# A change to a kernel

A Trainium2 kernel in raw Bass. Each change is traced through the code before it is run; then its result is given, and at the end why.

## The inputs

From the reference program:

~~~python
D_MODEL = 1024
BATCH = 1
SEQ = 256
DEPTH = 2
ATT_Q_HEADS = 8
ATT_KV_HEADS = 2
ATT_HEAD_DIM = 64
WINDOW = 128
ATT_BLOCK = 128
REL_BUCKETS = 32
REL_MAX_DIST = 128
HG_HEADS = 4
HG_DK = 128
HG_DV = 128
HG_CHUNK = 16
ATT_Q_W = ATT_Q_HEADS * ATT_HEAD_DIM
ATT_KV_W = ATT_KV_HEADS * ATT_HEAD_DIM
HG_K_W = HG_HEADS * HG_DK
HG_V_W = HG_HEADS * HG_DV
IN_SPLITS = (ATT_Q_W, ATT_KV_W, ATT_KV_W, HG_K_W, HG_K_W, HG_V_W, HG_V_W, D_MODEL, D_MODEL)
IN_WIDTH = sum(IN_SPLITS)
FFN_DENSE = 2816
N_EXPERTS = 8
TOP_K = 2
FFN_EXPERT = 3584
N_DENSE = (DEPTH + 1) // 2
N_MOE = DEPTH // 2
PLE_DIM = 256
EPS = 1e-6
kernel_name = 'hybrid_swa_hgrn2_moe_ple_trunk'
_drawn_inputs = setup_inputs
def setup_inputs(seed: int = 0) -> dict:
    key = jax.random.key(seed)
    ks = jax.random.split(key, 24)
    f32 = jnp.float32
    nrm = lambda k, shp, s: jax.random.normal(k, shp, f32) * s
    return {
        'x': nrm(ks[0], (BATCH, SEQ, D_MODEL), 1.0),
        'p': nrm(ks[1], (DEPTH, BATCH, SEQ, PLE_DIM), 1.0),
        'w_in': nrm(ks[2], (DEPTH, D_MODEL, IN_WIDTH), D_MODEL ** -0.5),
        'sinks': nrm(ks[3], (DEPTH, ATT_Q_HEADS), 0.5),
        'rel_bias': nrm(ks[4], (REL_BUCKETS, ATT_Q_HEADS), 0.5),
        'lb_logits': nrm(ks[5], (DEPTH, HG_K_W), 1.0),
        'hgrn_norm': 1.0 + nrm(ks[6], (DEPTH, HG_DV), 0.01),
        'w_branch_a': nrm(ks[7], (DEPTH, ATT_Q_W, D_MODEL), ATT_Q_W ** -0.5),
        'w_branch_b': nrm(ks[8], (DEPTH, HG_V_W, D_MODEL), HG_V_W ** -0.5),
        'w_out': nrm(ks[9], (DEPTH, D_MODEL, D_MODEL), D_MODEL ** -0.5),
        'norm_mix': 1.0 + nrm(ks[10], (DEPTH, D_MODEL), 0.01),
        'norm_ffn': 1.0 + nrm(ks[11], (DEPTH, D_MODEL), 0.01),
        'norm_ple': 1.0 + nrm(ks[12], (DEPTH, D_MODEL), 0.01),
        'dense_w1': nrm(ks[13], (N_DENSE, D_MODEL, FFN_DENSE), D_MODEL ** -0.5),
        'dense_w3': nrm(ks[14], (N_DENSE, D_MODEL, FFN_DENSE), D_MODEL ** -0.5),
        'dense_w2': nrm(ks[15], (N_DENSE, FFN_DENSE, D_MODEL), FFN_DENSE ** -0.5),
        'router_w': nrm(ks[16], (N_MOE, D_MODEL, N_EXPERTS), D_MODEL ** -0.5),
        'moe_w1': nrm(ks[17], (N_MOE, N_EXPERTS, D_MODEL, FFN_EXPERT), D_MODEL ** -0.5),
        'moe_w3': nrm(ks[18], (N_MOE, N_EXPERTS, D_MODEL, FFN_EXPERT), D_MODEL ** -0.5),
        'moe_w2': nrm(ks[19], (N_MOE, N_EXPERTS, FFN_EXPERT, D_MODEL), FFN_EXPERT ** -0.5),
        'ple_proj': nrm(ks[20], (DEPTH, PLE_DIM, D_MODEL), PLE_DIM ** -0.5),
        'ple_gate': nrm(ks[21], (DEPTH, D_MODEL, D_MODEL), D_MODEL ** -0.5),
        'final_norm': 1.0 + nrm(ks[22], (D_MODEL,), 0.01),
    }
def setup_inputs(seed=0):
    import zlib
    import numpy as np
    out = dict(_drawn_inputs(seed))
    spreads = {}
    factors = {'sinks': 12.106,
     'hgrn_norm': 15.551,
     'norm_mix': 2.757,
     'norm_ple': 55.888,
     'final_norm': 31.791,
     'norm_ffn': 8.0}
    for name, (base, spread) in spreads.items():
        noise = np.random.default_rng([zlib.crc32(name.encode()), seed]).standard_normal(out[name].shape)
        drawn = base * np.exp(spread * noise) if base else spread * noise
        out[name] = __import__('jax').numpy.asarray(drawn.astype(out[name].dtype))
    for name, factor in factors.items():
        out[name] = (out[name] * factor).astype(out[name].dtype)
    return out
~~~

## The kernel

This version passes the check below. Parts that the changes do not touch are left out, as marked.

~~~python
from contextlib import ExitStack
import numpy as np
import concourse.bass as bass
from concourse import mybir
F32 = mybir.dt.float32
F32R = mybir.dt.float32r
I32 = mybir.dt.int32
U32 = mybir.dt.uint32
ALU = mybir.AluOpType
ACT = mybir.ActivationFunctionType
AX = mybir.AxisListType
P = 128
D = 1024
DT = D // P
S = 256
TT = S // P
DEPTH = 2
QH, KVH, HD = 8, 2, 64
GROUP = QH // KVH
BUCKETS = 32
MAX_DIST = 128
HH = 4
# ... lines 23 to 28 left out
PLE = 256
KP = PLE // P
# ... lines 31 to 35 left out
CHUNK_N = 2048
HALF = CHUNK_N // 2
RAW = 6
SPLIT = 3
G_MIX, G_FFN, G_PLE, G_HN, LB, OMLB = 0, 8, 16, 24, 25, 29
PCOLS = 33
VROWS = 25
R_LB = DEPTH * VROWS
R_FIN = R_LB + DEPTH * HH
# ... lines 45 to 53 stand in the diff
X_ORDER = (["ssq"] + ["sc"] * 8 + ["p"] * 8 + ["kt", "st"] + ["o", "pt", "pt", "pv"] * 4 + ["osq"] * 2 + ["ssq"] * 2)
X_DRAIN = "".join("D" if k in ("p", "sc", "pv") else "A" for k in X_ORDER)
NX = len(X_ORDER)
XA, XD = X_DRAIN.count("A"), X_DRAIN.count("D")
X_FFN, X_PLE = NX - 2, NX - 1
RING, X_RING = 3, 5
X_BANKS, P_BANKS = (1, 2, 4, 5), (6, 0)
def nth(kind, n):
    return [i for i, k in enumerate(X_ORDER) if k == kind][n]
def mixer_steps():
    s = [("hf", h) for h in range(4)] + [("hq", h) for h in range(4)] + [("gates", 0)]
    s += [("hi", i) for i in range(4)] + [("scan", 0)] + [("aq", i) for i in range(4)] + [("decay", 0)]
    s += [("ak", 0), ("av", 0), ("av", 1), ("swap", 0)]
    s += [("sc", h) for h in range(8)] + [("softmax", 0)] + [("p", i) for i in range(4)]
    s += [("hg", 0), ("p", 4), ("p", 5), ("hg", 1), ("probs", 0), ("p", 6), ("p", 7), ("hg", 2), ("kt", 0), ("hg", 3)]
    s += [("ga", 0), ("st", 0), ("ga", 1)]
# ... lines 70 to 77 stand in the diff
        s += [("wo", d)] * (d < DT) + [("ssq", d - 2)] * (d >= 2)
    return s
STEPS = mixer_steps()
# ... lines 81 to 87 left out
MIXER = []
for first_col, unit, n in ((O_HF, U_HF, 2), (O_HQ, U_HQ, 2), (O_HI, U_HI, 2), (O_AQ, U_AQ, 2), (O_AK, U_AV, 1),
                           (O_HG, U_HG, 2), (O_GA, U_GA, 4), (O_GB, U_GB, 4)):
    MIXER += [("in", first_col + 256 * i, 256, unit + 2 * i + 1) for i in range(n)]
K_YA = len(MIXER)
MIXER += [("wa", 512 * i, 512, U_YA + 4 * i + 3) for i in range(2)]
K_YB = len(MIXER)
# ... lines 95 to 101 stand in the diff
assert all(n % SPLIT == 0 and 2 * n % RAW == 0 for n in (NM, ND, NX_E, NP))
LAYER_CHUNKS = NM + ND + NP
K_DENSE, K_EMBED = NM, NM + ND
K_EXPERTS = LAYER_CHUNKS + NM
EMBED_STEP = LAYER_CHUNKS + NE * NX_E - ND
# ... lines 107 to 114 stand in the diff
    with ctx:
        def sb(name, shape, dt=F32):
            return ctx.enter_context(nc.sbuf_tensor(name, shape, dt))
        def sem(name):
            return ctx.enter_context(nc.semaphore(name))
        bias_rows_dram = nc.dram_tensor("bias_rows_dram", (QH, P, 384), F32, kind="Internal").ap()
# ... lines 121 to 123 left out
        hT = sb("hT", [P, DT, S])
        u_hi = sb("u_hi", [P, DT, S], F32R)
# ... lines 126 to 129 left out
        before = consts_sb[:, C_LT:C_LT + P]
# ... lines 131 to 138 left out
        gain = sb("gain", [P, PCOLS])
# ... lines 140 to 142 left out
        p_T = sb("p_T", [P, DEPTH, KP, S])
# ... lines 144 to 147 left out
        gA = sb("gA", [P, DT, S])
        gB = sb("gB", [P, DT, S])
# ... lines 150 to 163 left out
        hG = msb("hG", [P, HH, S])
# ... lines 165 to 172 left out
        aK = msb("aK", [P, KVH, S])
# ... lines 174 to 185 left out
        act_hi = sb("act_hi", [P, 2, 2, S], F32R)
        act_lo = sb("act_lo", [P, 2, 2, S], F32R)
        gate_cols = sb("gate_cols", [P, TT, P])
# ... lines 189 to 194 stand in the diff
        slot_act = sb("slot_act", [P, 2, 2 * P])
        y_tok = sb("y_tok", [P, D])
        comb = sb("comb", [P, S])
        sel_slot = sb("sel_slot", [P, TT, CAP])
        gate_slot = sb("gate_slot", [P, TT, CAP])
        x_in, out_rows = (g[:].rearrange("p d s -> p (d s)").rearrange("p (t n) -> p t n", t=TT) for g in (gB, gA))
        p_in = hG[:].rearrange("p d s -> p (d s)").rearrange("p (l t n) -> p l t n", l=DEPTH, t=TT)
        onehot = sc[0:BUCKETS, 0, :]
        bias_out = sc[0:QH, 1, :]
        rel_sb = sc[0:BUCKETS, 2, 0:QH]
# ... lines 205 to 210 left out
        bank = [ctx.enter_context(nc.psum_tensor(f"bank{i}", [P, 512], F32)) for i in range(8)]
        raw_loaded = [sem(f"raw_loaded{i}") for i in range(RAW)]
        hi_done, lo_done = sem("hi_done"), sem("lo_done")
        consts_in, vec_in, x_loaded, small_in, p_loaded, sc_in = (
            sem(n) for n in ("consts_in", "vec_in", "x_loaded", "small_in", "p_loaded", "sc_in"))
        setup_pe, setup_dve, lb_exp, bias_row_ready, bias_rows_out, bias_in, set_const = (
            sem(n) for n in ("setup_pe", "setup_dve", "lb_exp", "bias_row_ready", "bias_rows_out", "bias_in", "set_const"))
        h_ready, h_ffn = sem("h_ready"), sem("h_ffn")
        sq_ready, rms_ready, u_ready = sem("sq_ready"), sem("rms_ready"), sem("u_ready")
        u_normed, u_hi_ready = sem("u_normed"), sem("u_hi_ready")
        branch_hi, branch_ready, merge_hi, merge_ready = (
            sem(n) for n in ("branch_hi", "branch_ready", "merge_hi", "merge_ready"))
        unit_done, unit_act, unit_dve = sem("unit_done"), sem("unit_act"), sem("unit_dve")
        aux_done, aux_act, aux_dve = sem("aux_done"), sem("aux_act"), sem("aux_dve")
# ... lines 225 to 231 stand in the diff
        d_result = sem("d_result")
        act_turned, starts_ready = sem("act_turned"), sem("starts_ready")
        p_hi_ready, p_split = sem("p_hi_ready"), sem("p_split")
        r_pe, r_act, r_dve, route_ready = sem("r_pe"), sem("r_act"), sem("r_dve"), sem("route_ready")
        slots_ready, gathered, us_copied, us_hi_ready, us_ready = (
            sem(n) for n in ("slots_ready", "gathered", "us_copied", "us_hi_ready", "us_ready"))
        y_act, y_dve, comb_tr, comb_ready, comb_done = (
            sem(n) for n in ("y_act", "y_dve", "comb_tr", "comb_ready", "comb_done"))
        fin_ready, fin_tr, row_ready, out_done = sem("fin_ready"), sem("fin_tr"), sem("row_ready"), sem("out_done")
        def wview(n, tiles, cols):
            return [w[:, n % SPLIT, 0:tiles * cols].rearrange("p (k n) -> p k n", k=tiles) for w in (w_hi, w_lo)]
        def columns(w, c0, n):
            return [part[:, :, c0:c0 + n] for part in w]
        def await_chunk(eng, n, turns):
            eng.wait_ge(lo_done, 2 * (n + 1) + RAW * turns)
# ... lines 247 to 256 left out
        def await_unit_read(eng, u, l):
            if UNITS[u] == "A":
                eng.wait_ge(unit_act, UA * l + UNITS[:u + 1].count("A"))
            else:
                eng.wait_ge(unit_dve, UD * l + UNITS[:u + 1].count("D"))
# ... lines 262 to 269 left out
        def ubank(u):
            return bank[u % RING]
# ... lines 272 to 307 left out
        mixer_turns = lambda l: LAYER_CHUNKS // SPLIT * l
        embed_turns = lambda l: EMBED_STEP // SPLIT * l
        @block.tensor
        def _(pe):
            mm = nc.tensor.matmul
# ... lines 313 to 323 left out
            def transpose(dst, a, parts=P):
                return nc.tensor.transpose(dst, a, consts_sb[0:parts, C_ID:C_ID + parts])
            def sum_of_squares(norm, unit, l, k):
                if k == 0:
                    await_aux_free(pe, unit, l)
                pe.wait_ge(sq_ready, 24 * l + 8 * norm + k + 1)
# ... lines 330 to 332 left out
            def unit_product(n, l, stationary, moving, tiles, await_k=None):
                await_unit_free(pe, n, l)
                product(ubank(n)[:, 0:S], stationary, moving, tiles, await_k).then_inc(unit_done, 1)
            def await_u(norm, l):
                def wait(k):
                    if k % 2 == 0:
                        pe.wait_ge(u_ready, 12 * l + 4 * norm + k // 2 + 1)
# ... lines 340 to 342 left out
            transpose(bank[0][:, 0:NVEC], vec_rows[0:NVEC, :], NVEC).then_inc(setup_pe, 1)
            pe.wait_ge(x_loaded, 16)
            for j in range(DT // 2):
                for k in (2 * j, 2 * j + 1):
# ... lines 347 to 362 stand in the diff
                    if stage in ("hf", "hq", "aq", "hg", "ga", "gb"):
                        c = {"hf": K_HF, "hq": K_HQ, "aq": K_AQ, "hg": K_HG, "ga": K_GA, "gb": K_GB}[stage] + i // 2
                        await_chunk(pe, c, mixer_turns(l))
                        unit_product(UNIT_OF[stage] + i, l, columns(wview(c, DT, 256), (i % 2) * P, P), stream, DT,
                                     await_k=await_u(0, l) if stage == "hf" and i == 0 else None)
                    elif stage == "hi":
                        half, t = i // 2, i % 2
                        await_chunk(pe, K_HI + half, mixer_turns(l))
                        unit_product(U_HI + i, l, columns(stream, t * P, P), wview(K_HI + half, DT, 256), DT)
                    elif stage == "ak":
                        await_chunk(pe, K_AK, mixer_turns(l))
# ... lines 374 to 376 left out
                    elif stage == "swap":
                        await_unit_read(pe, U_AK, l)
                        await_unit_free(pe, U_SW, l)
# ... lines 380 to 469 left out
            def swiglu_all(order, n0, turns, pairs0, used, act_ready, result=None):
                last_pair = len(order) // 3 - 1
                for i, (m, j) in enumerate(order):
# ... lines 473 to 490 left out
                    else:
                        if m == "w1" and j >= 2:
                            pe.wait_ge(act_ready, pairs0 + j - 1)
                        w = wview(n0 + i, DT, 2 * P)
                        for a in range(2):
# ... lines 496 to 503 stand in the diff
                    for a in range(2):
                        last = transpose(bank[j % 2][:, a * P:(a + 1) * P], slot_act[:, j % 2, a * P:(a + 1) * P])
                    last.then_inc(act_turned, 1)
                pe.wait_ge(us_ready, e + 1)
                for i, (m, j) in enumerate(EXPERT):
# ... lines 509 to 511 left out
                    await_chunk(pe, n, NX_E // SPLIT * e)
# ... lines 513 to 548 left out
            def gather():
                for d in range(DT):
                    for t in range(TT):
                        last = mm(bank[4 + d // 4][:, (d % 4) * CAP:(d % 4 + 1) * CAP], u_tok[:, t, d * P:(d + 1) * P],
                                  sel_slot[:, t, :], start=(t == 0), stop=(t == TT - 1))
# ... lines 554 to 560 stand in the diff
                           stop=(k == DT - 1))
                transpose(bank[0][:, 0:P], gB[:, 0, 0:P]).then_inc(r_pe, 1)
                for t in range(TT):
# ... lines 564 to 573 left out
                mm(bank[5][:, 16:24], ones, picked[:, 1, :], start=False, stop=True).then_inc(r_pe, 1)
# ... lines 575 to 584 left out
                with pe.Else():
                    with pe.Fori(0, NE) as e:
                        pe.wait_ge(h_ffn, 4 * e + 4)
                        pe.wait_ge(slots_ready, e + 1)
                        for t in range(TT):
                            last = mm(bank[0][:, t * P:(t + 1) * P], gate_cols[:, t, :], ident, start=True, stop=True)
                        last.then_inc(gathered, 1)
                        pe.wait_ge(us_copied, e + 1)
# ... lines 593 to 617 stand in the diff
                    sum_of_squares(3, 0, l, k)
            for k in range(DT):
                pe.wait_ge(fin_ready, k + 1)
                for t in range(TT):
                    last = transpose(bank[4 + 2 * t + k // 4 if t == 0 else 6 + k // 4][:, (k % 4) * P:(k % 4 + 1) * P],
                                     gB[:, k, t * P:(t + 1) * P])
            last.then_inc(fin_tr, 1)
        @block.scalar
        def _(act):
            fn = nc.scalar.activation
            act.dma_start(vec_rows[0:NVEC, :], vectors).then_inc(vec_in, 16)
            act.dma_start(x_in, x.rearrange("(t p) n -> p t n", p=P)).then_inc(x_loaded, 16)
            act.dma_start(onehot, buckets).then_inc(sc_in, 16)
            act.dma_start(rel_sb, rel_bias).then_inc(sc_in, 16)
            act.dma_start(mask_row, outside).then_inc(sc_in, 16)
            act.dma_start(p_in, p.rearrange("l (t p) n -> p l t n", p=P)).then_inc(p_loaded, 16)
# ... lines 634 to 637 left out
            act.wait_ge(setup_dve, 1)
            fn(lbt[:, 0:2, :], lbt[:, 0:2, :], ACT.Exp).then_inc(lb_exp, 1)
            def rms(unit, l):
                act.wait_ge(aux_done, NX * l + unit + 1)
                fn(rstd[:], ssq_bank(unit)[:, 0:S], ACT.Ln, scale=1.0 / D, bias=eps[:]).then_inc(aux_act, 1)
                act.drain()
                fn(rstd[:], rstd[:], ACT.Exp, scale=-0.5).then_inc(rms_ready, 1)
            def square(k0, n=1):
                fn(gA[:, k0:k0 + n, :], hT[:, k0:k0 + n, :], ACT.Square).then_inc(sq_ready, n)
            def split_hi(n, turns, size=HALF):
                for half in range(2):
                    raw, hi, _ = half_views(n, half, size)
# ... lines 650 to 659 stand in the diff
                act.wait_ge(aux_done, NX * l + u + 1)
# ... lines 661 to 669 stand in the diff
                        unit_wait(U_HF + i, l)
                        fn(hF[:, i, :], ubank(U_HF + i)[:, 0:S], ACT.Sigmoid).then_inc(unit_act, 1)
                    elif stage == "gates":
                        act.wait_ge(f_ready, l + 1)
                        fn(hF[:], hF[:], ACT.Ln).then_inc(logf_ready, 1)
                    elif stage == "scan":
                        act.wait_ge(scan_ready, l + 1)
                        fn(hE[:], hA[:], ACT.Exp).then_inc(exp_ready, 1)
                        fn(hKi[:], hA[:], ACT.Exp, scale=-1.0).then_inc(exp_ready, 1)
                        act.wait_ge(diff_ready, l + 1)
                        fn(hF[:], hF[:], ACT.Exp).then_inc(exp_ready, 1)
                    elif stage == "aq":
                        unit_wait(U_AQ + i, l)
                        fn(aQ[:, i, :], ubank(U_AQ + i)[:, 0:S], ACT.Copy, scale=HD ** -0.5).then_inc(unit_act, 1)
                    elif stage in ("kt", "st"):
                        u = nth(stage, 0)
                        aux_wait(u, l)
                        fn(kend if stage == "kt" else state[:], xbank(u)[:], ACT.Copy).then_inc(aux_act, 1)
                    elif stage == "softmax":
                        act.wait_ge(max_ready, l + 1)
                        for b in range(2):
                            for h in range(QH):
                                s = sc[:, h, 0:P] if b == 0 else sc[:, h, P:P + S]
                                j = b * QH + h
                                fn(s, s, ACT.Exp, bias=smax[:, 1, j:j + 1], accum_out=smax[:, 2, j:j + 1])
# ... lines 695 to 701 stand in the diff
                        fn(dst[:, i, :], ubank(u)[:, 0:S], ACT.Sigmoid).then_inc(unit_act, 1)
                    elif stage == "pt":
                        u = nth("pt", i)
# ... lines 705 to 707 left out
                        fn(pT[:, i % 2, :], xbank(u)[:, 0:384], ACT.Copy).then_inc(aux_act, 1)
                    elif stage == "o":
                        u = nth("o", i)
                        aux_wait(u, l)
                        fn(hK[:, i, :], xbank(u)[:, 0:S], ACT.Square).then_inc(osq_ready, 1)
                        fn(hO[:, i, :], xbank(u)[:, 0:S], ACT.Copy).then_inc(aux_act, 1)
                    elif stage == "osq":
                        u = nth("osq", i)
                        aux_wait(u, l)
                        r = hE[:, 2 * i:2 * i + 2, :].rearrange("p h s -> p (h s)")
# ... lines 718 to 723 stand in the diff
                    elif stage == "branch":
                        if i == 0:
                            await_aux_read(act, nth("pv", 3), l)
                            fn(br_hi[:, 0:4, :], aO[:], ACT.Copy).then_inc(branch_hi, 1)
                        else:
                            act.wait_ge(yb_ready, l + 1)
                            fn(br_hi[:, 4:8, :], hO[:], ACT.Copy).then_inc(branch_hi, 1)
                    elif stage == "merge":
                        unit_wait(U_YB + 2 * i + 1, l)
                        act.wait_ge(merged, 8 * l + 2 * i + 2)
                        fn(u_hi[:, 2 * i:2 * i + 2, :], gA[:, 2 * i:2 * i + 2, :], ACT.Copy).then_inc(merge_hi, 1)
            def swiglu_all(order, n0, turns, pairs0, chunks0, used, silu_sem, mul_sem, hi_sem, act_ready, result=None):
# ... lines 736 to 771 left out
            def moe():
                for t in range(TT):
                    for half in range(2):
                        act.wait_ge(r_pe, 2 + 2 * t + half)
                        fn(u_tok[:, t, 512 * half:512 * half + 512], bank[2 * t + half][:], ACT.Copy).then_inc(r_act, 1)
                act.wait_ge(r_dve, 2)
                fn(ex, ex, ACT.Exp).then_inc(r_act, 1)
                act.wait_ge(route_ready, 1)
                fullest = act.value_load(flag[0:1, 0:1], min_val=0, max_val=S)
                with act.If(fullest <= CAP):
                    act.wait_ge(us_copied, 1)
                    fn(us_hi[:], us[:], ACT.Copy).then_inc(us_hi_ready, 1)
                    fn(y_tok[:, 0:512], consts_sb[:, 0:512], ACT.Copy, scale=0.0).then_inc(y_act, 1)
                    with act.Fori(0, NE) as e:
                        expert(e)
                with act.Else():
                    with act.Fori(0, NE) as e:
                        swiglu_all(EXPERT, K_EXPERTS, NX_E // SPLIT * e, PE_ * e, NX_E * e, m_used, m_silu, m_mul, m_hi, m_act)
                act.drain()
            for q in range(4):
                act.wait_ge(h_ready, 2 * q + 2)
                square(2 * q, 2)
# ... lines 794 to 806 stand in the diff
                    moe()
# ... lines 808 to 830 stand in the diff
        @block.gpsimd
        def _(pool):
            pool.memset(eps[:], EPS).then_inc(set_const, 1)
# ... lines 834 to 837 left out
            pool.dma_start(bias_rows_dram, bias_out.unsqueeze(1).to_broadcast([QH, P, 384])).then_inc(bias_rows_out, 16)
# ... lines 839 to 841 left out
            with pool.Fori(0, DEPTH) as l:
                pool.wait_ge(consts_in, 16)
                pool.wait_ge(setup_pe, 4 + DT // 2)
                pool.wait_ge(h_ready, 8 * l + 8)
                starts = scan_mask.unsqueeze(1).to_broadcast([P, HH * NCH, CHUNK])
                pool.tensor_tensor(chunk_starts.rearrange("p (c t) -> p c t", t=CHUNK), starts, starts,
                                   ALU.mult).then_inc(starts_ready, 1)
                for g in range(LEVELS):
# ... lines 850 to 857 left out
                        factor = factor[:, :, 0:2]
                    for h in range(HH):
                        last = pool.tensor_tensor(k_level[g][:, h, :].rearrange("p (b t) -> p b t", t=size),
# ... lines 861 to 866 stand in the diff
            dve.wait_ge(setup_pe, 1)
            raw = bank[0]
            v.tensor_copy(params[:, :, 0:VROWS], raw[:, 0:R_LB].rearrange("p (l n) -> p l n", l=DEPTH))
            v.tensor_copy(fin_gain[:], raw[:, R_FIN:R_FIN + DT])
            v.tensor_copy(lbt[:, 0:2, :], raw[:, R_LB:R_FIN].rearrange("p (l n) -> p l n", l=DEPTH))
# ... lines 872 to 876 left out
            last.then_inc(setup_dve, 1)
            for j in range(DT // 2):
                dve.wait_ge(setup_pe, 2 + j)
                v.tensor_copy(hT[:, 2 * j:2 * j + 2, :], bank[X_BANKS[j]][:].rearrange("p (k s) -> p k s", k=2)).then_inc(h_ready, 2)
            dve.wait_ge(setup_pe, 2 + DT // 2)
            dve.wait_ge(sc_in, 48)
            v.tensor_tensor(bias_out, bank[7][0:QH, 0:384], mask_row, ALU.add).then_inc(bias_row_ready, 1)
# ... lines 884 to 903 left out
            def normed(norm, l, gains):
                def lo(j):
                    dve.wait_ge(u_hi_ready, 12 * l + 4 * norm + j + 1)
                    two = slice(2 * j, 2 * j + 2)
                    v.tensor_tensor(u_lo[:, two, :], gB[:, two, :], u_hi[:, two, :].bitcast(F32),
                                    ALU.subtract).then_inc(u_ready, 1)
                dve.wait_ge(rms_ready, 3 * l + norm + 1)
                for j in range(4):
                    norm_tile(2 * j, gains)
                    norm_tile(2 * j + 1, gains).then_inc(u_normed, 1)
                    if j:
                        lo(j - 1)
                lo(3)
            def split_lo(n, turns, size=HALF):
                for half in range(2):
                    raw, hi, lo = half_views(n, half, size)
                    dve.wait_ge(hi_done, 2 * n + half + 1 + RAW * turns)
                    v.tensor_tensor(lo, raw, hi.bitcast(F32), ALU.subtract).then_inc(lo_done, 1)
            def unit_wait(u, l):
                dve.wait_ge(unit_done, NU * l + u + 1)
            def aux_wait(u, l):
                dve.wait_ge(aux_done, NX * l + u + 1)
# ... lines 926 to 933 stand in the diff
                        unit_wait(U_HQ + i, l)
                        v.tensor_copy(hQ[:, i, :], ubank(U_HQ + i)[:, 0:S]).then_inc(unit_dve, 1)
                    elif stage == "gates":
                        await_unit_read(dve, U_HF + 3, l)
# ... lines 938 to 941 left out
                        v.tensor_scalar(hK[:], hF[:], -1.0, 1.0, ALU.mult, ALU.add).then_inc(f_ready, 1)
                    elif stage == "hi":
                        unit_wait(U_HI + i, l)
                        half, t = i // 2, i % 2
                        v.tensor_copy(hV[:, t, half * 256:half * 256 + 256], ubank(U_HI + i)[:, 0:S]).then_inc(unit_dve, 1)
                    elif stage == "scan":
                        dve.wait_ge(logf_ready, l + 1)
                        dve.wait_ge(starts_ready, l + 1)
                        v.tensor_tensor_scan(hA[:].rearrange("p h s -> p (h s)"), chunk_starts,
                                             hF[:].rearrange("p h s -> p (h s)"), 0.0, ALU.mult, ALU.add).then_inc(scan_ready, 1)
# ... lines 952 to 956 left out
                    elif stage == "decay":
# ... lines 958 to 972 left out
                        v.tensor_tensor(hQ[:], hQ[:], hE[:], ALU.mult).then_inc(hgrn_ready, 1)
                        for g in range(LEVELS):
                            dve.drain()
                            size = CHUNK << g
                            if g < 2:
                                out_, in_ = q_level[g][:].rearrange("p h s -> p (h s)"), (hQ if g == 0 else q_level[0])[:].rearrange("p h s -> p (h s)")
                                v.tensor_tensor(out_.rearrange("p (b t) -> p b t", t=size), in_.rearrange("p (b t) -> p b t", t=size),
                                                q_factor[g][:].unsqueeze(2).to_broadcast([P, HH * NCH >> g, size]),
                                                ALU.mult).then_inc(q_ready, 1)
                            else:
                                for h in range(HH):
                                    factor = q_factor[g][:, 4 * h + 2:4 * h + 4].unsqueeze(2).to_broadcast([P, 2, size])
                                    last = v.tensor_tensor(q_level[g][:, h, :].rearrange("p (b t) -> p b t", t=size),
# ... lines 986 to 995 stand in the diff
                    elif stage == "p":
                        h, part = i // 2, i % 2
                        u = nth("p", i)
# ... lines 999 to 1001 left out
                        if part == 0:
                            v.tensor_copy(rstd[:].rearrange("p (t n) -> p t n", t=TT), got[:, 0])
                            v.tensor_tensor(pm[:, h], got[:, 1], pair_masks[:, 0:1, :].to_broadcast([P, TT, P]),
                                            ALU.mult).then_inc(aux_dve, 1)
# ... lines 1006 to 1022 left out
                    elif stage == "softmax":
# ... lines 1024 to 1035 left out
                        v.tensor_copy(smax[:, 5, :], smax[:, 1, :]).then_inc(max_ready, 1)
                    elif stage == "probs":
                        dve.wait_ge(exp_done, l + 1)
# ... lines 1039 to 1041 left out
                        dve.drain()
                        v.tensor_tensor(sc[:, :, 0:P], sc[:, :, 0:P],
                                        smax[:, 4, 0:QH].unsqueeze(2).to_broadcast([P, QH, P]), ALU.mult)
# ... lines 1045 to 1053 stand in the diff
                        v.tensor_copy(aO[:, i, :], xbank(u)[:, 0:S]).then_inc(aux_dve, 1)
                    elif stage == "ynorm":
                        dve.wait_ge(orms_ready, 2 * l + 2)
                        v.tensor_tensor(hO[:], hO[:], hE[:], ALU.mult)
                        dve.drain()
                        v.scalar_tensor_tensor(hO[:], hO[:], gain[:, G_HN:G_HN + 1], hG[:], ALU.mult,
                                               ALU.mult).then_inc(yb_ready, 1)
                    elif stage == "ya":
                        await_unit_read(dve, U_GA + i, l)
                        unit_wait(U_YA + i, l)
                        v.tensor_tensor(gA[:, i, :], gA[:, i, :], ubank(U_YA + i)[:, 0:S], ALU.mult).then_inc(unit_dve, 1)
                    elif stage == "yb":
# ... lines 1066 to 1073 stand in the diff
                        v.tensor_tensor(br_lo[:, part, :], (aO if i == 0 else hO)[:], br_hi[:, part, :].bitcast(F32),
                                        ALU.subtract).then_inc(branch_ready, 1)
                    elif stage == "merge":
                        dve.wait_ge(merge_hi, 4 * l + i + 1)
                        part = slice(2 * i, 2 * i + 2)
                        v.tensor_tensor(u_lo[:, part, :], gA[:, part, :], u_hi[:, part, :].bitcast(F32),
                                        ALU.subtract).then_inc(merge_ready, 1)
                    elif stage == "wo":
                        unit_wait(U_WO + i, l)
                        v.tensor_tensor(hT[:, i, :], hT[:, i, :], ubank(U_WO + i)[:, 0:S], ALU.add).then_inc(unit_dve, 1)
            def swiglu_all(order, n0, turns, pairs0, chunks0, used, silu_sem, mul_sem, hi_sem, act_ready, by_gate, result=None):
                for i, (m, j) in enumerate(order):
# ... lines 1086 to 1089 left out
                    if m == "w3":
                        dve.wait_ge(used, chunks0 + i + 1)
# ... lines 1092 to 1230 left out
            with dve.Fori(0, DEPTH) as l:
                v.tensor_copy(gain[:], params[:, bass.ds(l, 1), :].rearrange("p a n -> p (a n)"))
                dve.drain()
                normed(0, l, gain[:, G_MIX:G_MIX + DT])
                split_lo(1, mixer_turns(l))
                split_lo(2, mixer_turns(l))
# ... lines 1237 to 1263 stand in the diff
            dve.wait_ge(fin_tr, 1)
            for t in range(TT):
                for half in range(2):
# ... lines 1267 to 1282 left out
def bias_tables():
# ... lines 1284 to 1290 left out
    onehot = ((np.arange(BUCKETS)[:, None] == bucket) & inside).astype(np.float32)
    outside = np.broadcast_to(np.where(inside, 0, NEG).astype(np.float32), (QH, 384))
    return onehot, np.ascontiguousarray(outside)
def kernel(**inputs):
# ... lines 1295 to 1302 left out
    onehot, outside = bias_tables()
# ... lines 1304 to 1317 left out
~~~

## The check

Each version is built for the chip and then run in the instruction-level simulator with its race detector on. The run must end, and the outputs must be finite and agree with the reference within bounds. A version can fail by a data race, a semaphore race, a deadlock, NaN or inf, wrong values, a read of memory that it has not written, or a refusal by the build. The simulator fills memory that was never written with NaN and refuses most reads of bytes that still belong to an earlier tile.

## Change 1, to the kernel above

~~~diff
--- before.py
+++ after.py
@@ -45,9 +45,9 @@
 NVEC = R_FIN + DT
 C_ID, C_ONE, C_LT, C_HM, C_PM, C_IO, C_SC, C_I8 = 0, 128, 256, 384, 512, 896, 1024, 1040
 C_N = 1048
-U_HF, U_HQ, U_HI, U_AQ, U_AK, U_AV, U_SW, U_HG, U_GA, U_GB, U_YA, U_YB, U_WO, U_PG, U_PP = (
+U_HF, U_HQ, U_HI, U_AQ, U_AK, U_AV, U_SW, U_HG, U_GA, U_GB, U_YA, U_YB, U_WO, U_PP, U_PG = (
     0, 4, 8, 12, 16, 17, 19, 20, 24, 32, 40, 48, 56, 64, 72)
-UNITS = "A" * 4 + "D" * 4 + "D" * 4 + "A" * 4 + "D" * 2 + "D" * 2 + "D" * 4 + "A" * 16 + "D" * 24 + "A" * 8 + "D" * 8
+UNITS = "A" * 4 + "D" * 8 + "A" * 4 + "A" + "D" * 2 + "A" + "A" * 4 + "A" * 16 + "D" * 24 + "A" * 8 + "A" * 8
 NU = len(UNITS)
 UA, UD = UNITS.count("A"), UNITS.count("D")
 X_SSQ = 0
@@ -70,8 +70,8 @@
     for i in range(4):
         s += [("o", i), ("ga", 2 * i + 2) if i < 3 else ("gb", 0), ("pt", 2 * i), ("pt", 2 * i + 1), ("pv", i)]
         s += [("ga", 2 * i + 3) if i < 3 else ("gb", 1)]
-    s += [("branch", 0), ("osq", 0), ("osq", 1), ("gb", 2), ("gb", 3), ("ynorm", 0), ("gb", 4), ("branch", 1)]
-    s += [("gb", 5), ("gb", 6), ("gb", 7)] + [("ya", d) for d in range(DT)]
+    s += [("osq", 0), ("gb", 2), ("osq", 1), ("gb", 3), ("branch", 0), ("gb", 4), ("ynorm", 0), ("gb", 5), ("gb", 6)]
+    s += [("branch", 1), ("gb", 7)] + [("ya", d) for d in range(DT)]
     for d in range(DT):
         s += [("yb", d)] + [("merge", d // 2)] * (d % 2)
     for d in range(DT + 2):
@@ -95,7 +95,7 @@
 MIXER += [("wb", 512 * i, 512, U_YB + 4 * i + 3) for i in range(2)]
 K_WO = len(MIXER)
 MIXER += [("wo", 256 * i, 256, U_WO + 2 * i + 1) for i in range(4)]
-EMBED = [("pg", 256 * i, 256, U_PG + 2 * i + 1) for i in range(4)] + [("pp", 512 * i, 512, U_PP + 4 * i + 3) for i in range(2)]
+EMBED = [("pp", 512 * i, 512, U_PP + 4 * i + 3) for i in range(2)] + [("pg", 256 * i, 256, U_PG + 2 * i + 1) for i in range(4)]
 K_HF, K_HQ, K_HI, K_AQ, K_AK, K_HG, K_GA, K_GB = (
     [c for m, c, _, _ in MIXER if m == "in"].index(o) for o in (O_HF, O_HQ, O_HI, O_AQ, O_AK, O_HG, O_GA, O_GB))
 NM, ND, NX_E, NP = len(MIXER), len(DENSE), len(EXPERT), len(EMBED)
@@ -107,8 +107,12 @@
 UNIT_OF = {"hf": U_HF, "hq": U_HQ, "hi": U_HI, "aq": U_AQ, "ak": U_AK, "av": U_AV, "swap": U_SW, "hg": U_HG,
            "ga": U_GA, "gb": U_GB, "ya": U_YA, "yb": U_YB, "wo": U_WO}
 LAST_OF = {unit: n for n, (_, _, _, unit) in enumerate(MIXER + EMBED)}
-def splits_after(stage, i):
-    return stage in UNIT_OF and UNIT_OF[stage] + i in LAST_OF and (stage, i) != ("wo", DT - 1)
+def chunk_used(stage, i):
+    if (stage, i) == ("merge", 3):
+        return LAST_OF[U_YB + 7]
+    if (stage, i) in (("wo", DT - 1), ("yb", DT - 1)):
+        return None
+    return LAST_OF.get(UNIT_OF[stage] + i) if stage in UNIT_OF else None
 def trunk(nc, x, p, w_in, sinks, rel_bias, vectors, w_branch_a, w_branch_b, w_out, dense_w1, dense_w3,
           dense_w2, router_w, moe_w1, moe_w3, moe_w2, ple_proj, ple_gate, consts, buckets, outside, out):
     ctx = ExitStack()
@@ -189,6 +193,7 @@
         gate_row = sb("gate_row", [P, S])
         p_hi = sb("p_hi", [P, KP, S], F32R)
         p_lo = sb("p_lo", [P, KP, S], F32R)
+        pp_out = sb("pp_out", [P, DT, S])
         us = sb("us", [P, DT, CAP])
         us_hi = sb("us_hi", [P, DT, CAP], F32R)
         us_lo = sb("us_lo", [P, DT, CAP], F32R)
@@ -225,7 +230,7 @@
         f_ready, logf_ready, scan_ready, exp_ready, diff_ready, hgrn_ready = (
             sem(n) for n in ("f_ready", "logf_ready", "scan_ready", "exp_ready", "diff_ready", "hgrn_ready"))
         pm_ready, factors_ready, q_ready, k_ready = sem("pm_ready"), sem("factors_ready"), sem("q_ready"), sem("k_ready")
-        gate_sig, max_ready, exp_done, prob_ready = sem("gate_sig"), sem("max_ready"), sem("exp_done"), sem("prob_ready")
+        max_ready, exp_done, prob_ready = sem("max_ready"), sem("exp_done"), sem("prob_ready")
         osq_ready, orms_ready, yb_ready, merged = sem("osq_ready"), sem("orms_ready"), sem("yb_ready"), sem("merged")
         d_used, d_silu, d_mul, d_hi, d_act = (sem(n) for n in ("d_used", "d_silu", "d_mul", "d_hi", "d_act"))
         m_used, m_silu, m_mul, m_hi, m_act = (sem(n) for n in ("m_used", "m_silu", "m_mul", "m_hi", "m_act"))
@@ -347,16 +352,6 @@
                     for t in range(TT):
                         c = (k % 2) * S + t * P
                         last = transpose(bank[X_BANKS[j]][:, c:c + P], x_in[:, t, k * P:(k + 1) * P])
-                last.then_inc(setup_pe, 1)
-            pe.wait_ge(sc_in, 48)
-            mm(bank[7][0:QH, 0:384], rel_sb, onehot, start=True, stop=True).then_inc(setup_pe, 1)
-            pe.wait_ge(p_loaded, 16)
-            pe.wait_ge(setup_dve, 1)
-            for l in range(DEPTH):
-                for k in range(KP):
-                    for t in range(TT):
-                        c = k * S + t * P
-                        last = transpose(bank[P_BANKS[l]][:, c:c + P], p_in[:, l, t, k * P:(k + 1) * P])
                 last.then_inc(setup_pe, 1)
             def mixer(l):
                 for stage, i in STEPS:
@@ -496,8 +491,15 @@
                             last = product(bank[2 * (j % 2) + (m == "w3")][:, a * S:(a + 1) * S], columns(w, a * P, P), stream, DT,
                                            await_k=await_u(1, 0) if result and i == 0 and a == 0 else None)
                     last.then_inc(used, 1)
+            def embed_input(units, l):
+                for i in units:
+                    c = K_EMBED + i // 4
+                    await_chunk(pe, c, embed_turns(l))
+                    pe.wait_ge(p_split, l + 1)
+                    unit_product(U_PP + i, l, columns(wview(c, KP, 512), (i % 4) * P, P), [p_hi, p_lo], KP)
             def dense(l):
                 swiglu_all(DENSE, K_DENSE, 0, 0, d_used, d_act, d_result)
+                embed_input(range(DT), l)
             def expert(e):
                 def turn_act(j):
                     pe.wait_ge(m_mul, PE_ * e + j + 3)
@@ -554,7 +556,7 @@
                     if d % 4 == 3:
                         last.then_inc(gathered, 1)
             def moe():
-                pe.wait_ge(u_ready, 20)
+                pe.wait_ge(u_normed, 20)
                 for t in range(TT):
                     for k in range(DT):
                         mm(bank[4][:, t * NE:(t + 1) * NE], gB[:, k, t * P:(t + 1) * P], rw[:, k, :], start=(k == 0),
@@ -593,25 +595,32 @@
                         swiglu_all(EXPERT, K_EXPERTS, NX_E // SPLIT * e, PE_ * e, m_used, m_act)
             for k in range(DT):
                 sum_of_squares(0, X_SSQ, 0, k)
+            pe.wait_ge(sc_in, 48)
+            mm(bank[7][0:QH, 0:384], rel_sb, onehot, start=True, stop=True).then_inc(setup_pe, 1)
+            pe.wait_ge(p_loaded, 16)
+            pe.wait_ge(setup_dve, 1)
+            for l in range(DEPTH):
+                for k in range(KP):
+                    for t in range(TT):
+                        c = k * S + t * P
+                        last = transpose(bank[P_BANKS[l]][:, c:c + P], p_in[:, l, t, k * P:(k + 1) * P])
+                last.then_inc(setup_pe, 1)
             with pe.Fori(0, DEPTH) as l:
                 mixer(l)
                 with pe.If(l < 1):
                     dense(l)
                 with pe.Else():
                     moe()
+                    embed_input(range(DT // 2), l)
                     for k in range(DT):
                         sum_of_squares(2, X_PLE, 1, k)
+                    embed_input(range(DT // 2, DT), l)
                     pe.drain()
                 for i in range(DT):
-                    c = K_EMBED + i // 2
+                    c = K_EMBED + 2 + i // 2
                     await_chunk(pe, c, embed_turns(l))
                     unit_product(U_PG + i, l, columns(wview(c, DT, 256), (i % 2) * P, P), stream, DT,
                                  await_k=await_u(2, l) if i == 0 else None)
-                for i in range(DT):
-                    c = K_EMBED + 4 + i // 4
-                    await_chunk(pe, c, embed_turns(l))
-                    pe.wait_ge(p_split, l + 1)
-                    unit_product(U_PP + i, l, columns(wview(c, KP, 512), (i % 4) * P, P), [p_hi, p_lo], KP)
                     if i >= 2:
                         sum_of_squares(3, 0, l, i - 2)
                 for k in (DT - 2, DT - 1):
@@ -650,10 +659,9 @@
                     i = 2 * n + half
                     act.wait_ge(raw_loaded[i % RAW], 16 * (i // RAW + 1) + 16 * turns)
                     fn(hi, raw, ACT.Copy).then_inc(hi_done, 1)
-            def u_parts(norm, l):
-                for j in range(4):
-                    act.wait_ge(u_normed, 12 * l + 4 * norm + j + 1)
-                    fn(u_hi[:, 2 * j:2 * j + 2, :], gB[:, 2 * j:2 * j + 2, :], ACT.Copy).then_inc(u_hi_ready, 1)
+            def u_part(norm, l, j):
+                act.wait_ge(u_normed, 12 * l + 4 * norm + j + 1)
+                fn(u_hi[:, 2 * j:2 * j + 2, :], gB[:, 2 * j:2 * j + 2, :], ACT.Copy).then_inc(u_hi_ready, 1)
             def unit_wait(u, l):
                 act.wait_ge(unit_done, NU * l + u + 1)
             def aux_wait(u, l):
@@ -661,9 +669,10 @@
             def mixer(l):
                 for stage, i in STEPS:
                     stage_work(stage, i, l)
-                    if splits_after(stage, i):
-                        unit_wait(UNIT_OF[stage] + i, l)
-                        split_hi(LAST_OF[UNIT_OF[stage] + i] + SPLIT, mixer_turns(l))
+                    used = chunk_used(stage, i)
+                    if used is not None:
+                        unit_wait(MIXER[used][3], l)
+                        split_hi(used + SPLIT, mixer_turns(l))
             def stage_work(stage, i, l):
                 if True:
                     if stage == "hf":
@@ -695,7 +704,7 @@
                         fn(smax[:, 3, :], smax[:, 3, :], ACT.Exp).then_inc(exp_done, 1)
                     elif stage == "hg":
                         unit_wait(U_HG + i, l)
-                        fn(hG[:, i, :], ubank(U_HG + i)[:, 0:S], ACT.Sigmoid).then_inc(gate_sig, 1)
+                        fn(hG[:, i, :], ubank(U_HG + i)[:, 0:S], ACT.Silu).then_inc(unit_act, 1)
                     elif stage in ("ga", "gb"):
                         u, dst = (U_GA + i, gA) if stage == "ga" else (U_GB + i, gB)
                         unit_wait(u, l)
@@ -718,6 +727,10 @@
                         fn(r, xbank(u)[:], ACT.Ln, scale=1.0 / P, bias=eps[:]).then_inc(aux_act, 1)
                         act.drain()
                         fn(r, r, ACT.Exp, scale=-0.5).then_inc(orms_ready, 1)
+                    elif stage in ("ak", "swap"):
+                        n = UNIT_OF[stage]
+                        unit_wait(n, l)
+                        fn(aK[:, int(stage == "swap"), :], ubank(n)[:, 0:S], ACT.Copy).then_inc(unit_act, 1)
                     elif stage == "wo":
                         await_unit_read(act, U_WO + i, l)
                         square(i)
@@ -794,13 +807,16 @@
             split_hi(0, 0)
             rms(X_SSQ, 0)
             with act.Fori(0, DEPTH) as l:
-                u_parts(0, l)
+                for j in range(4):
+                    u_part(0, l, j)
                 split_hi(1, mixer_turns(l))
                 split_hi(2, mixer_turns(l))
                 mixer(l)
                 rms(X_FFN, l)
-                u_parts(1, l)
+                for j in range(4):
+                    u_part(1, l, j)
                 split_hi(NM - 1 + SPLIT, mixer_turns(l))
+                fn(p_hi[:], p_T[:, bass.ds(l, 1)].rearrange("p a k s -> p (a k) s"), ACT.Copy).then_inc(p_hi_ready, 1)
                 with act.If(l < 1):
                     swiglu_all(DENSE, K_DENSE, 0, 0, 0, d_used, d_silu, d_mul, d_hi, d_act, d_result)
                 with act.Else():
@@ -808,23 +824,31 @@
                     for q in range(4):
                         act.wait_ge(h_ffn, 4 * NE + 4 + q + 1)
                         square(2 * q, 2)
-                rms(X_PLE, l)
-                u_parts(2, l)
                 with act.If(l < 1):
                     split_hi(K_DENSE + ND - 1 + SPLIT, 0)
-                fn(p_hi[:], p_T[:, bass.ds(l, 1)].rearrange("p a k s -> p (a k) s"), ACT.Copy).then_inc(p_hi_ready, 1)
+                for j in range(4):
+                    if j == 0:
+                        rms(X_PLE, l)
+                    u_part(2, l, j)
+                    for i in (2 * j, 2 * j + 1):
+                        unit_wait(U_PP + i, l)
+                        fn(pp_out[:, i, :], ubank(U_PP + i)[:, 0:S], ACT.Copy).then_inc(unit_act, 1)
+                for c in (0, 1):
+                    unit_wait(U_PP + 4 * c + 3, l)
+                    split_hi(K_EMBED + SPLIT + c, embed_turns(l))
                 for i in range(DT):
                     unit_wait(U_PG + i, l)
                     fn(gA[:, i, :], ubank(U_PG + i)[:, 0:S], ACT.Sigmoid).then_inc(unit_act, 1)
-                    c = LAST_OF.get(U_PG + i)
-                    if c is not None and c + SPLIT < NM + NP:
-                        split_hi(K_EMBED + c - NM + SPLIT, embed_turns(l), HALF if c - NM + SPLIT < 4 else HALF // 2)
+                    if i == 1:
+                        split_hi(K_EMBED + 5, embed_turns(l))
+                    if i >= 1:
+                        act.wait_ge(h_ready, 8 * l + 8 + i)
+                        square(i - 1)
+                act.wait_ge(h_ready, 8 * l + 8 + DT)
+                square(DT - 1)
+                rms(0, l + 1)
                 with act.If(l < 1):
                     split_hi(0, mixer_turns(1))
-                for i in range(DT):
-                    act.wait_ge(h_ready, 8 * l + 8 + i + 1)
-                    square(i)
-                rms(0, l + 1)
             act.wait_ge(row_ready, 4)
             act.dma_start(out.rearrange("(t p) n -> p t n", p=P), out_rows).then_inc(out_done, 16)
             act.wait_ge(out_done, 16)
@@ -861,6 +885,9 @@
                                                   keys[:, h, :].rearrange("p (b t) -> p b t", t=size),
                                                   factor[:, h, :].unsqueeze(2).to_broadcast([P, factor.shape[2], size]), ALU.mult)
                     last.then_inc(k_ready, 1)
+                for i in range(DT):
+                    await_unit_read(pool, U_YB + i, l)
+                    pool.tensor_tensor(gA[:, i, :], gA[:, i, :], gB[:, i, :], ALU.add).then_inc(merged, 1)
         @block.vector
         def _(dve):
             v = nc.vector
@@ -926,8 +953,9 @@
             def mixer(l):
                 for stage, i in STEPS:
                     stage_work(stage, i, l)
-                    if splits_after(stage, i):
-                        split_lo(LAST_OF[UNIT_OF[stage] + i] + SPLIT, mixer_turns(l))
+                    used = chunk_used(stage, i)
+                    if used is not None:
+                        split_lo(used + SPLIT, mixer_turns(l))
             def stage_work(stage, i, l):
                 if True:
                     if stage == "hq":
@@ -986,10 +1014,6 @@
                                                            q_level[1][:, h, P:S].rearrange("p (b t) -> p b t", t=size),
                                                            factor, ALU.mult)
                                 last.then_inc(q_ready, 1)
-                    elif stage in ("ak", "swap"):
-                        n = UNIT_OF[stage]
-                        unit_wait(n, l)
-                        v.tensor_copy(aK[:, int(stage == "swap"), :], ubank(n)[:, 0:S]).then_inc(unit_dve, 1)
                     elif stage == "av":
                         unit_wait(U_AV + i, l)
                         v.tensor_copy(aV[:, i, :], ubank(U_AV + i)[:, P:2 * P]).then_inc(unit_dve, 1)
@@ -1045,9 +1069,6 @@
                         v.tensor_tensor(sc[:, :, P:P + S], sc[:, :, P:P + S],
                                         smax[:, 4, QH:2 * QH].unsqueeze(2).to_broadcast([P, QH, S]),
                                         ALU.mult).then_inc(prob_ready, 1)
-                    elif stage == "hg":
-                        dve.wait_ge(gate_sig, 4 * l + i + 1)
-                        v.tensor_tensor(hG[:, i, :], hG[:, i, :], ubank(U_HG + i)[:, 0:S], ALU.mult).then_inc(unit_dve, 1)
                     elif stage == "pv":
                         u = nth("pv", i)
                         aux_wait(u, l)
@@ -1066,8 +1087,6 @@
                         await_unit_read(dve, U_GB + i, l)
                         unit_wait(U_YB + i, l)
                         v.tensor_tensor(gB[:, i, :], gB[:, i, :], ubank(U_YB + i)[:, 0:S], ALU.mult).then_inc(unit_dve, 1)
-                        dve.drain()
-                        v.tensor_tensor(gA[:, i, :], gA[:, i, :], gB[:, i, :], ALU.add).then_inc(merged, 1)
                     elif stage == "branch":
                         dve.wait_ge(branch_hi, 2 * l + i + 1)
                         part = slice(4 * i, 4 * i + 4)
@@ -1237,27 +1256,28 @@
                 mixer(l)
                 normed(1, l, gain[:, G_FFN:G_FFN + DT])
                 split_lo(NM - 1 + SPLIT, mixer_turns(l))
+                dve.wait_ge(p_hi_ready, l + 1)
+                v.tensor_tensor(p_lo[:], p_T[:, bass.ds(l, 1)].rearrange("p a k s -> p (a k) s"), p_hi[:].bitcast(F32),
+                                ALU.subtract).then_inc(p_split, 1)
                 with dve.If(l < 1):
                     swiglu_all(DENSE, K_DENSE, 0, 0, 0, d_used, d_silu, d_mul, d_hi, d_act, False, d_result)
                 with dve.Else():
                     moe()
-                normed(2, l, gain[:, G_PLE:G_PLE + DT])
                 with dve.If(l < 1):
                     split_lo(K_DENSE + ND - 1 + SPLIT, 0)
-                dve.wait_ge(p_hi_ready, l + 1)
-                v.tensor_tensor(p_lo[:], p_T[:, bass.ds(l, 1)].rearrange("p a k s -> p (a k) s"), p_hi[:].bitcast(F32),
-                                ALU.subtract).then_inc(p_split, 1)
-                for c in range(SPLIT, NP):
-                    split_lo(K_EMBED + c, embed_turns(l), HALF if c < 4 else HALF // 2)
+                normed(2, l, gain[:, G_PLE:G_PLE + DT])
+                for c in (0, 1):
+                    split_lo(K_EMBED + SPLIT + c, embed_turns(l))
+                for i in range(DT):
+                    await_unit_read(dve, U_PG + i, l)
+                    v.tensor_tensor(gA[:, i, :], gA[:, i, :], pp_out[:, i, :], ALU.mult)
+                    dve.drain()
+                    v.tensor_tensor(hT[:, i, :], hT[:, i, :], gA[:, i, :], ALU.add).then_inc(h_ready, 1)
+                    if i == 1:
+                        split_lo(K_EMBED + 5, embed_turns(l))
+                dve.drain()
                 with dve.If(l < 1):
                     split_lo(0, mixer_turns(1))
-                for i in range(DT):
-                    await_unit_read(dve, U_PG + i, l)
-                    unit_wait(U_PP + i, l)
-                    v.tensor_tensor(gA[:, i, :], gA[:, i, :], ubank(U_PP + i)[:, 0:S], ALU.mult).then_inc(unit_dve, 1)
-                    dve.drain()
-                    v.tensor_tensor(hT[:, i, :], hT[:, i, :], gA[:, i, :], ALU.add).then_inc(h_ready, 1)
-                dve.drain()
             dve.wait_ge(rms_ready, 3 * DEPTH + 1)
             for k in range(DT):
                 norm_tile(k, fin_gain[:]).then_inc(fin_ready, 1)
~~~

### Trace

1. Hunks in order.
- The unit table swaps U_PP to 64 and U_PG to 72. `UNITS` gives ak, swap, hg and PP to "A".
- STEPS reorders branch, osq and ynorm.
- EMBED puts pp chunks (0, 1) ahead of pg (2..5).
- `chunk_used` replaces `splits_after`.
- `pp_out` [P,8,256] F32 is new, 8 KiB per partition.
- `gate_sig` is removed.
- PE: the bias and p transposes (banks 7, 6, 0) move after the first sum of squares; new `embed_input` in dense and around the MoE sum of squares; the router waits on `u_normed`.
- ACT: `u_part`, Silu for hg, copies for ak/swap, early p_hi, copies of PP into `pp_out`, squares interleaved with PG.
- Pool: the gA + gB adds, incrementing `merged`.
- DVE: early p_lo, reordered splits, final product from `pp_out`.

2. Unit counts. `"A"*4 + "D"*8 + "A"*4 + "A" + "D"*2 + "A" + "A"*4 + "A"*16 + "D"*24 + "A"*8 + "A"*8` is 4+8+4+1+2+1+4+16+24+8+8 = 80 = NU. Index 16 (ak) is A, 17 and 18 (av) D, 19 (swap) A, 20..23 A, 64..79 A. Each matches its reader: `fn(aK...).then_inc(unit_act, 1)`, `fn(hG...Silu).then_inc(unit_act, 1)`, `fn(pp_out...).then_inc(unit_act, 1)`. The totals agree.

3. Could the moved setup starve someone? PE now needs `sq_ready` before setup_pe 6, 7 and 8. ACT squares wait `h_ready` 2q+2, and DVE raises that to 8 with setup_pe 2..5 only, before its wait for `2 + DT // 2` = 6. So no cycle arises. The sum of squares uses aux unit 0, bank 3 + 0 if the X ring sits above the three unit banks; banks 7, 6 and 0 are others. The bank 0 transposes precede unit 0 in bank 0, which `await_k=await_u(0, l)` holds behind `u_ready`. DVE raises `u_ready` in its layer loop, after setup. The p_T copies themselves are in left-out lines.

4. Is `merged` met correctly? Pool waits for each U_YB+i read in order, then adds. gA[i] was written by "ya", an earlier DVE unit, whose completion a count on unit_dve covers. ACT waits `merged >= 8*l + 2*i + 2`, 8 per layer. The operands are SBUF, legal for GpSimd. In layer 1 the Pool instructions wait on unit_dve for layer 1, so they follow layer 0's uses of gA. This holds.

5. Chunk splitting in the mixer: yb 7 returns None, and (merge, 3) returns `LAST_OF[U_YB + 7]`, with `MIXER[used][3]` = U_YB+7. ACT and DVE share the function, so their orders agree. PE's wo 0..3 use chunks already split three ahead.

6. Early p_hi: ACT copies after `split_hi(NM - 1 + SPLIT)`, and DVE waits `p_hi_ready` there too. Layer 0's PE readers of p_hi completed before layer 1, since ACT waited for the U_PP units. PE waits `p_split >= l + 1`. That orders both halves.

7. Size of pp chunks. Formerly pp was split with `HALF if c < 4 else HALF // 2`, so two pieces of 512 filled `wview(c, KP, 512)`, columns 0..1023. Now pp is K_EMBED+0 and +1, and no printed call passes `HALF // 2`. They fall to the splits three chunks ahead inside `swiglu_all` or the expert code. Those lines, the loader and `half_views` are left out. If those splits use the default size, the second piece would land at column 1024 while PE reads 512..1023. This is a likely value fault, or a race on the raw data, but it rests on unseen lines.

8. Ring of three banks across the dense branch. PE issues `embed_input(range(DT), l)` after the dense FFN. Unit 64 goes to bank 64%3 = 1, 65 to 2, 66 to 0, 67 to 1 again. So unit 67 must wait until unit 64 is read. ACT reads 64 only after `rms(X_PLE, l)` and `u_part(2, l, 0)`. In layer 0 no printed PE `sum_of_squares(2, ...)` follows embed_input, so it must be inside the dense `swiglu_all` (the `result` argument), ahead of unit 64. ACT can then proceed: aux_done arrives, rms_ready goes out, and DVE runs `normed(2, ...)`, giving u_normed. Layer 0 goes through.

9. The same in the MoE branch, layer 1. PE order is:
`embed_input(range(DT // 2), l)`, then
`for k in range(DT): sum_of_squares(2, X_PLE, 1, k)`, then
`embed_input(range(DT // 2, DT), l)`.
The first call is i = 0, 1, 2, 3, units 64, 65, 66, 67. Units 64..66 need units 61..63 (wo), read by DVE long before. Unit 67 enters `await_unit_free(n, l)`, whose body is left out, but with `bank[u % RING]` and RING = 3 its occupant is unit 64, read by the ACT increment number UA*l + count("A") up to 64.

10. Who raises that count? ACT after `moe()`: squares on h_ffn, then `for j in range(4): if j == 0: rms(X_PLE, l)`. `rms` begins `act.wait_ge(aux_done, NX * l + unit + 1)` for X_PLE. Only PE's `sum_of_squares(2, X_PLE, 1, k)` supplies that completion, queued behind unit 67. The copy of unit 64 into `pp_out` is behind this wait and behind `u_part`, which waits `u_normed` from DVE's `normed(2, ...)`, itself waiting `rms_ready`.

11. Can anything else break the cycle? Earlier ACT counts cannot reach it: unit 64 is the first A unit after gb 7 (unit 39), and no other ACT instruction increments unit_act between. PE waits in program order on its own queue. So PE stands at unit 67, ACT at rms, DVE at rms_ready. Three units would fit, the fourth does not.

12. Remaining places. The final DVE product reads pp_out after a U_PG read count, which on ACT's queue follows the pp_out copies. `square(i-1)` overwrites gA[i-1] after h_ready says DVE has used it. Router: gB is complete at u_normed 20 = 12 + 4 + 4.

13. Weighing: the layer 1 cycle among unit 67, ACT's rms and the X_PLE sum is certain on every schedule. The pp split size is a second suspicion, visible at the end as values, or earlier only if it races. The forecast is that the run stops in layer 1, with PE, ACT and DVE waiting on each other.

Verdict before the run: it deadlocks (chance of passing: 4 in 100).

### Result

The version deadlocked.

~~~text
DeadlockException: Deadlock detected!
simulate(): machine quiescent with 22 timeline(s) still parked — deadlock:
  core 0 I-10360: parked on SemWait { wait: SyncWait { sync_type: semaphore, id: 135, ant_name: Some("aux_done"), wait_mode: sem_ge_reg, wait_value: None, wait_reg: Some("Activation_tmp_10356") }, receive_overhead_ns: 8 }
  core 0 I-12755: parked on SemWait { wait: SyncWait { sync_type: semaphore, id: 124, ant_name: Some("rms_ready"), wait_mode: sem_ge_reg, wait_value: None, wait_reg: Some("DVE_tmp_10820") }, receive_overhead_ns: 7 }
  core 0 I-12892: parked on SemWait { wait: SyncWait { sync_type: semaphore, id: 97, ant_name: Some("barrier_Pool_Activation_PE_DVE_SP_release"), wait_mode: sem_ge_imm, wait_value: Some(1), wait_reg: None }, receive_overhead_ns: 0 }
  core 0 I-12894: parked on SemWait { wait: SyncWait { sync_type: semaphore, id: 96, ant_name: Some("barrier_Pool_Activation_PE_DVE_SP_gather"), wait_mode: sem_ge_imm, wait_value: Some(4), wait_reg: None }, receive_overhead_ns: 8 }
  core 0 I-8320: parked on SemWait { wait: SyncWait { sync_type: semaphore, id: 133, ant_name: Some("unit_act"), wait_mode: sem_ge_reg, wait_value: None, wait_reg: Some("PE_tmp_8317") }, receive_overhead_ns: 29 }
[cut]
~~~

## Trying a fix

Steps 9 to 11 found this fault. `I-8320` is PE parked on `unit_act`, `I-10360` is ACT on `aux_done`, and `I-12755` is DVE on `rms_ready`. A repair must put at most `RING` embed units before the `X_PLE` sum and the rest after it.

~~~diff
--- before.py
+++ after.py
@@ -612,8 +612,8 @@
                 with pe.Else():
                     moe()
-                    embed_input(range(DT // 2), l)
+                    embed_input(range(RING), l)
                     for k in range(DT):
                         sum_of_squares(2, X_PLE, 1, k)
-                    embed_input(range(DT // 2, DT), l)
+                    embed_input(range(RING, DT), l)
                     pe.drain()
                 for i in range(DT):
~~~

Units 64 to 66 need only banks that the `wo` units left, so PE reaches the `X_PLE` sum, ACT passes `rms`, and unit 67 follows the read of unit 64. Order and number of units stay as they were, so every count holds. The cycle closes for certain. The deadlock may have hidden step 7's suspicion: `pp` pieces likely split at the default size, which would give wrong values. That weighs about as much as a pass. Chance of passing: 56 in 100.

The patched version gave wrong values.

~~~text
output 0 (1, 256, 1024): relative error 2.591e-02 (under 2e-2 is asked for); farthest at (0, 50, 226): 9.767821311950684 for -0.30510464310646057
~~~

### A second try, on top of the first

The first fault is gone: the run ends, and the error it hid now shows, 2.591e-02 where under 2e-2 is asked for. It is likely step 7's suspicion. A `pp` chunk has `KP` = 2 tiles of 512 columns, so each loaded piece has 512 values. Before the change its splits passed `HALF // 2`; the EMBED line moved it to `K_EMBED` + 0 and + 1, which no printed split writes. `swiglu_all` likely splits them at the default `HALF` = 1024, placing tile 1 at column 1024, while `wview(c, KP, 512)` reads it at 512, where leftovers lie. A repair needs reader and splitter to agree on the place. Those splits are left out, so the reader in `embed_input` is mended: `wview(c, KP, HALF)` puts tile 1 at 1024 and ends at 2048 = `CHUNK_N`. It serves both layers; the `pg` chunks are full size.

~~~diff
--- before.py
+++ after.py
@@ -497,5 +497,5 @@
                     await_chunk(pe, c, embed_turns(l))
                     pe.wait_ge(p_split, l + 1)
-                    unit_product(U_PP + i, l, columns(wview(c, KP, 512), (i % 4) * P, P), [p_hi, p_lo], KP)
+                    unit_product(U_PP + i, l, columns(wview(c, KP, HALF), (i % 4) * P, P), [p_hi, p_lo], KP)
             def dense(l):
                 swiglu_all(DENSE, K_DENSE, 0, 0, d_used, d_act, d_result)
~~~

With a tile pitch of `HALF`, columns 0 to 511 of each pitch hold the two loaded pieces, and `(i % 4) * P` stays below 512, so the leftovers are never multiplied. No count, wait or space changes, and `lo_done` still covers both halves. The risk is that `half_views` or the loader places the second piece otherwise, or that another value fault remains; the small error fits a wrong `pp` term beside a large `hT`. Chance of passing: 83 in 100.

The patched version passed the check.

The last run confirms both edits together, and the first try's run shows that the first alone ends the deadlock and leaves wrong values; the patched version was not run on a chip. The patch cures both faults. It gives up one unit, 67, of the four issued ahead of the `X_PLE` sum. The first try's "must" is too strict: copies of embed units into `pp_out` placed on ACT ahead of `rms(X_PLE, l)` would also free the banks. Its "The cycle closes" should read that the cycle is broken. Where the pieces lie was a guess at left-out lines, which the pass supports but does not show. No further place is seen.

## Why change 1 failed

Engines run their streams in order, and a wait cannot be met by an increment queued behind it. Before the change the MoE branch put the `X_PLE` sum ahead of the PG and PP products. By the printed counts, in layer 1 PE needs `unit_act` 46 + 31 = 77, ACT `aux_done` 39 + 38 + 1 = 78 and DVE `rms_ready` 6. The message prints no values, so the layer is likely rather than shown.

A chip would hang too: the Trainium skill's page on debugging hangs names an unsatisfiable set of semaphore waits as a cause.

The second fault has its own rule: whoever reads a split chunk must use the tile pitch at which it was split. The size lay with the splits of chunks `K_EMBED` + 4 and + 5, and the reader matched it, until the EMBED line moved `pp` to chunks whose splits are left out. `lo_done` counts halves, not columns, so no wait catches the difference. This rests on the runs and on those unseen lines.

The trace in hindsight. The forecast was right. Steps 9 to 11 decided it and hold.

Step 9 relied on the left-out body of `await_unit_free`; PE parked on `unit_act` supports its reading. Step 8 inferred a sum inside the left-out `swiglu_all`, and step 3 guessed the X ring's banks.

Step 7's second fault was real, and the deadlock hid it. With only the order mended the run ended with wrong values, no race; with the view at pitch `HALF` as well, the patched version passed. The bodies of `half_views` and `swiglu_all` stay unseen, so the default size of the splits is supported rather than shown.

To carry over. When products are moved ahead of a step that their reader waits for, count them against the bank ring: with RING banks, only RING may be issued before that step if the reader frees none until after it.
